# A change to a kernel

A Trainium2 kernel in Tile for eight cores. Each change is traced through the code before it is run; then its result is given, and at the end why.

## The inputs

From the reference program:

~~~python
D_MODEL = 1024
BATCH = 1
SEQ = 1024
DEPTH = 1
DEC_BATCH = 1
DEC_SEQ = 256
PAST_LEN = 128
GRID_W = 64
BLOCK = 128
WINDOW = 128
ROPE_THETA = 10000.0
EPS = 1e-6
NEG_INF = -1e30
A_HEADS = 16
A_KV = 4
A_HD = 64
A_Q = A_HEADS * A_HD
A_KVW = A_KV * A_HD
B_HEADS = 8
B_KV = 2
B_HD = 128
B_Q = B_HEADS * B_HD
B_KVW = B_KV * B_HD
IN_COLS = A_Q + 2 * A_KVW + B_Q + 2 * B_KVW
IN_SPLITS = (A_Q, A_Q + A_KVW, A_Q + 2 * A_KVW, A_Q + 2 * A_KVW + B_Q, A_Q + 2 * A_KVW + B_Q + B_KVW)
N_BRANCH = 2
PK_HEADS = 8
N_KEYS = 128
N_EXPERTS = N_KEYS * N_KEYS
PK_DIM = 256
PK_HALF = PK_DIM // 2
PK_TOPK = 16
PEER_CHUNK = 128
kernel_name = 'hybrid_window_axial_peer_encoder'
_drawn_inputs = setup_float32
def setup_float32(seed: int = 0) -> dict:
    key = jax.random.key(0)
    ks = jax.random.split(key, 20)
    f32 = jnp.float32
    D = D_MODEL
    def nrm(k, shape, scale):
        return jax.random.normal(k, shape, f32) * scale
    return {
        'x_prompt': nrm(ks[0], (BATCH, SEQ, D), 1.0),
        'x_sample': nrm(ks[1], (DEC_BATCH, DEC_SEQ, D), 1.0),
        'g_mix': 1.0 + nrm(ks[2], (DEPTH, D), 0.02),
        'w_in': nrm(ks[3], (DEPTH, D, IN_COLS), D ** -0.5),
        'w_gate': nrm(ks[4], (DEPTH, D, N_BRANCH * D), D ** -0.5),
        'b_gate': nrm(ks[5], (DEPTH, N_BRANCH * D), 0.02),
        'sink': nrm(ks[6], (DEPTH, A_HEADS), 0.5),
        'q_norm_g': 1.0 + nrm(ks[7], (DEPTH, B_HD), 0.02),
        'k_norm_g': 1.0 + nrm(ks[8], (DEPTH, B_HD), 0.02),
        'w_oa': nrm(ks[9], (DEPTH, A_Q, D), A_Q ** -0.5),
        'w_ob': nrm(ks[10], (DEPTH, B_Q, D), B_Q ** -0.5),
        'w_out': nrm(ks[11], (DEPTH, D, D), D ** -0.5),
        'g_ffn': 1.0 + nrm(ks[12], (DEPTH, D), 0.02),
        'w_query': nrm(ks[13], (DEPTH, D, PK_HEADS * PK_DIM), D ** -0.5),
        'sub_keys': nrm(ks[14], (DEPTH, PK_HEADS, 2, N_KEYS, PK_HALF), PK_HALF ** -0.5),
        'expert_u': nrm(ks[15], (DEPTH, N_EXPERTS, D), D ** -0.5),
        'expert_v': nrm(ks[16], (DEPTH, N_EXPERTS, D), PK_HEADS ** -0.5),
        'g_final': 1.0 + nrm(ks[17], (D,), 0.02),
    }
def setup_float32(seed=0):
    import zlib
    import numpy as np
    out = dict(_drawn_inputs(seed))
    spreads = {}
    factors = {'g_mix': 4.646,
     'b_gate': 8.0,
     'sink': 8.0,
     'q_norm_g': 8.0,
     'k_norm_g': 8.0,
     'g_final': 8.251,
     'g_ffn': 8.0}
    for name, (base, spread) in spreads.items():
        noise = np.random.default_rng([zlib.crc32(name.encode()), seed]).standard_normal(out[name].shape)
        drawn = base * np.exp(spread * noise) if base else spread * noise
        out[name] = __import__('jax').numpy.asarray(drawn.astype(out[name].dtype))
    for name, factor in factors.items():
        out[name] = (out[name] * factor).astype(out[name].dtype)
    return out
def setup_inputs():
    return {k: jnp.asarray(v).astype(jnp.bfloat16) for k, v in setup_float32(0).items()}
~~~

## The kernel

This version passes the check below. Parts that the changes do not touch are left out, as marked.

~~~python
from contextlib import ExitStack
import numpy as np
import concourse.bass as bass
from concourse import mybir
from concourse.kernels.custom_comms.mesh import (
    tile_mesh_allgather_device,
    tile_mesh_alltoall_device,
)
F16 = mybir.dt.float16
BF16 = mybir.dt.bfloat16
F32 = mybir.dt.float32
U16 = mybir.dt.uint16
AF = mybir.ActivationFunctionType
OP = mybir.AluOpType
AX = mybir.AxisListType
CORES = [list(range(8))]
SH8 = ("core_a", "core_b", "hbm")
EPS = 1e-6
OWN = 160
HALF = 80
COUNTS = [16, 8, 5, 4, 3, 2, 2, 2] + [1] * 8
STARTS = [sum(COUNTS[:i]) for i in range(16)]
NCAND = 50
def input_shard_spec():
    return {
        "sink": (None, SH8),
        "w_query": (None, None, SH8),
        "sub_keys": (None, SH8, None, None, None),
# ... lines 29 to 50 stand in the diff
    with es:
        _body(tc, nc, es, ins, outs)
def _body(tc, nc, es, ins, outs):
    pid = nc.sync.partition_id()
    xp, xs = ins["x_prompt"][0], ins["x_sample"][0]
    pp = es.enter_context(tc.sbuf_pool(name="persist", bufs=1))
    ps = es.enter_context(tc.psum_pool(name="ps", bufs=2))
    def PB(shape, dt=F32, name="pbig"):
        return ps.tile(shape, dt, tag="pbig", name=name)
    def PA(shape, dt=F32, name="pa"):
        return ps.tile(shape, dt, tag="pa", name=name)
    def PC(shape, dt=F32, name="pc"):
        return ps.tile(shape, dt, tag="pc", name=name)
    id16 = pp.tile([128, 128], F16, name="id16")
    nc.vector.memset(id16[:], 1.0)
    nc.gpsimd.affine_select(out=id16[:], in_=id16[:], pattern=[[-1, 128]], compare_op=OP.is_equal,
                            fill=0.0, base=0, channel_multiplier=1)
    idbf = pp.tile([128, 128], BF16, name="idbf")
    nc.vector.tensor_copy(idbf[:], id16[:])
    onesbf = pp.tile([128, 128], BF16, name="onesbf")
# ... lines 71 to 77 stand in the diff
    rgt = ExitStack()
    UT_pool = rgt.enter_context(tc.sbuf_pool(name="utp", bufs=1, side="right"))
    UT = UT_pool.tile([128, 8, 16, 128], BF16, name="UT")
    mix = ExitStack()
    hp = mix.enter_context(tc.sbuf_pool(name="hp", bufs=1))
# ... lines 83 to 149 stand in the diff
    nc.gpsimd.memset(msk[:], 0.0)
    nc.gpsimd.affine_select(out=msk[:, 0, :], in_=msk[:, 0, :], pattern=[[1, 128]], compare_op=OP.is_ge,
# ... lines 152 to 258 stand in the diff
        po = PC([128, 128], F16, name="po")
        nc.tensor.transpose(po[:], o_tok[:], id16[:])
        if t < 8:
            nc.vector.tensor_copy(dst[:, t, 0:128], po[:])
        else:
            s0 = (t - 8) * 4
            nc.vector.tensor_copy(dst[:, s0:s0 + 4, 128:160], po[:].rearrange("p (s q) -> p s q", s=4))
    def attn_b(t):
        k0, nk = (0, 8) if t < 8 else (8, 2)
        S = PB([128, 1024], name="S")
# ... lines 269 to 278 stand in the diff
        nc.vector.reciprocal(rd[:], den[:])
# ... lines 280 to 286 stand in the diff
            nc.vector.tensor_copy(PT[:, :nk, :], pT[:, :nk, :])
        po = PC([128, 128], name="pob")
        for k in range(nk):
            nc.tensor.matmul(po[:], PT[:, k, :], vb[:, k0 + k, :], start=(k == 0), stop=(k == nk - 1))
        o_tok = wk.tile([128, 128], F16, name="otb", bufs=2)
        nc.scalar.activation(out=o_tok[:], in_=po[:], func=AF.Copy, scale=rd[:])
        emit_oT(o_tok, osB, t)
    def attn_a(t):
        lo_t, hi_t = (0, 8) if t < 8 else (8, 10)
        ks = [k for k in (t - 1, t, t + 1) if lo_t <= k < hi_t]
        W = len(ks) * 128
        S = PB([128, 2, 512], name="Sa")
        for h in range(2):
            nc.tensor.matmul(S[:, h, :W], qa2[:, h, t * 128:(t + 1) * 128], kaT[:, ks[0] * 128:ks[0] * 128 + W], start=True, stop=True, skip_group_check=True)
            for z, k in enumerate(ks):
                if k != t:
                    nc.tensor.matmul(S[:, h, z * 128:(z + 1) * 128], id16[:], msk[:, 0 if k < t else 1, :], start=False,
                                     stop=True, skip_group_check=True)
# ... lines 305 to 311 stand in the diff
        nc.scalar.activation(out=es_[:], in_=es_[:], func=AF.Exp)
        for h in range(2):
            nc.scalar.activation(out=P[:, h, :W], in_=S[:, h, :W], func=AF.Exp, bias=nm[:, h:h + 1], scale=0.125, accum_out=den[:, h:h + 1])
        nc.vector.tensor_tensor(out=den[:], in0=den[:], in1=es_[:], op=OP.add)
        nc.vector.reciprocal(den[:], den[:])
        pT = PA([128, 8, 128], F16, name="pPTa")
        n = len(ks)
# ... lines 319 to 325 stand in the diff
            nc.vector.tensor_copy(PT[:, :2 * n, :], pT[:, :2 * n, :])
        po = PC([128, 128], name="poa")
        for h in range(2):
            for z, k in enumerate(ks):
                nc.tensor.matmul(po[:, h * 64:(h + 1) * 64], PT[:, h * n + z, :], va[:, k, :], start=(z == 0), stop=(z == n - 1))
        o_tok = wk.tile([128, 128], F16, name="ota", bufs=2)
# ... lines 332 to 375 stand in the diff
        pn = PC([128, n], name="pn")
        for c in range(8):
            nc.tensor.matmul(pn[:], onesbf[:], sq[:, c, :], start=(c == 0), stop=(c == 7))
        r = pool.tile([128, n], F32, name="nr")
        nc.vector.tensor_scalar(out=r[:], in0=pn[:], scalar1=1.0 / 1024, scalar2=EPS, op0=OP.mult, op1=OP.add)
        nc.scalar.activation(out=r[:], in_=r[:], func=AF.Sqrt)
        nc.vector.reciprocal(r[:], r[:])
        return r
    h2own = pp.tile([128, 8, OWN], F16, name="h2own")
    r = norm_bcast(x1T[:], OWN, hp)
    for c in range(8):
        nc.vector.scalar_tensor_tensor(out=h2own[:, c, :], in0=x1T[:, c, :], scalar=gffn[:, c:c + 1], in1=r[:], op0=OP.mult, op1=OP.mult)
    mix.close()
    vp = es.enter_context(tc.sbuf_pool(name="vp", bufs=1, reuse_waits="tile"))
    V = vp.tile([128, 16, 1024], BF16, name="V")
    ev = ins["expert_v"][0].rearrange("(j p) d -> p j d", p=128)
    act = vp.tile([128, 16, 2, 640], F16, name="act")
    rp = rgt.enter_context(tc.sbuf_pool(name="rp", bufs=1, side="right", reuse_waits="tile"))
    h2 = rp.tile([128, 8, 8, OWN], F16, name="h2")
    gsend = rp.tile([128, 8, 16, HALF], F16, name="gsend")
# ... lines 396 to 403 stand in the diff
    nc.gpsimd.iota(ja[:], pattern=[[1, 16]], base=0, channel_multiplier=0, allow_small_or_imprecise_dtypes=True)
    stt = rt.tile([128, 2, 16], F16, name="stt")
    for a in range(16):
        nc.gpsimd.memset(stt[:, 0, a:a + 1], float(STARTS[a]))
        nc.gpsimd.memset(stt[:, 1, a:a + 1], float(STARTS[a] - (STARTS[a - 1] if a else 0)))
    qT = rt.tile([128, 2, 640], F16, name="qT")
    B4 = lambda ap: ap
    def routing(hf):
        for p in range(2):
# ... lines 413 to 420 stand in the diff
        for t in range(5):
            sc = PC([128, 2, 128], name="sc")
            for p in range(2):
                nc.tensor.matmul(sc[:, p, :], qT[:, p, t * 128:(t + 1) * 128], keysT[:, p, :], start=True, stop=True)
            for p in range(2):
                rest = rt.tile([128, 128], F32, name="rest", bufs=2)
                nc.vector.max(out=v[:, t, p, 0:8], in_=sc[:, p, :])
                nc.vector.max_index(out=ix[:, t, p, 0:8], in_max=v[:, t, p, 0:8], in_values=sc[:, p, :])
                nc.vector.match_replace(out=rest[:], in_to_replace=v[:, t, p, 0:8], in_values=sc[:, p, :], imm_value=-3e38)
# ... lines 430 to 432 left out
        for a in range(8):
            n = COUNTS[a]
            nc.vector.tensor_tensor(out=cand[:, :, STARTS[a]:STARTS[a] + n], in0=v[:, :, 1, 0:n],
                                    in1=v[:, :, 0, a:a + 1].broadcast_to([128, 5, n]), op=OP.add)
        nc.vector.tensor_tensor(out=cand[:, :, 42:50], in0=v[:, :, 0, 8:16], in1=v[:, :, 1, 0:1].broadcast_to([128, 5, 8]), op=OP.add)
# ... lines 438 to 463 left out
        sa = rt.tile([128, 5, 16], F16, name="sa", bufs=1)
# ... lines 465 to 469 left out
        with nc.allow_low_precision(reason="integers below 128"):
            nc.vector.tensor_reduce(out=tr[:, :, 0, :], in_=M2[:], axis=AX.X, op=OP.add)
        for t in range(5):
            nc.gpsimd.tensor_tensor(out=M[:, t], in0=M[:, t], in1=stt[:, 1, :].unsqueeze(1).broadcast_to([128, 16, 16]), op=OP.mult)
        with nc.allow_low_precision(reason="integers below 128"):
            nc.vector.tensor_reduce(out=sa[:], in_=M[:], axis=AX.X, op=OP.add)
        nc.vector.tensor_tensor(out=sb[:], in0=pf[:], in1=sa[:], op=OP.subtract)
        for t in range(5):
            nc.vector.tensor_tensor(out=M2[:, t], in0=sb[:, t, :].unsqueeze(2).broadcast_to([128, 16, 16]),
                                    in1=ja[:].unsqueeze(1).broadcast_to([128, 16, 16]), op=OP.is_equal)
            nc.vector.tensor_tensor(out=M2[:, t], in0=M2[:, t], in1=ixf[:, t, 1, :].unsqueeze(1).broadcast_to([128, 16, 16]), op=OP.mult)
        with nc.allow_low_precision(reason="integers below 128"):
            nc.vector.tensor_reduce(out=tr[:, :, 1, :], in_=M2[:], axis=AX.X, op=OP.add)
        ts = rt.tile([16, 3, 640], F16, name="ts", tag="M", bufs=1)
        for t in range(5):
            pt = PC([16, 3, 128], F16, name="ptr")
            for f in range(3):
                nc.tensor.transpose(pt[:, f, :], tr[:, t, f, :], id16[:])
            nc.scalar.copy(ts[:, :, t * 128:(t + 1) * 128], pt[:])
        lst = rt.tile([128, 3, HALF], F16, name="lst", bufs=2)
        tile_mesh_alltoall_device(tc, lst[:], ts[:], "R k f (S t) -> S (R k) f t", replica_groups=CORES)
        return lst
    def scatter(hf, lst):
        for g in range(10):
            oh = []
            for f in range(2):
                o = rt.tile([128, 128, 8], F16, name=f"oh{f}", bufs=2)
                nc.vector.tensor_tensor(out=o[:], in0=iot[:], in1=lst[:, f, g * 8:(g + 1) * 8].unsqueeze(1).broadcast_to([128, 128, 8]), op=OP.is_equal)
# ... lines 498 to 504 stand in the diff
                    nc.tensor.matmul(pg[:, k, :], ow[:, :, q * 4 + k], oh[0][:, :, q * 4 + k], start=True, stop=True)
                tk = g * 8 + q * 4
                nc.scalar.copy(gsend[:, :, :, tk:tk + 4].rearrange("p s j t -> p t (s j)"), pg[:])
        grecv[hf] = vp.tile([128, 8, 16, HALF], F16, name="grecv")
        tile_mesh_alltoall_device(tc, grecv[hf][:], gsend[:], "R p S j t -> S p R j t", replica_groups=CORES)
    def experts_u(hf):
        for j in range(16):
            pu = PB([128, 2, 512], name="pact")
            for g in range(2):
                for c in range(8):
                    nc.tensor.matmul(pu[:, g, 0:320], UT[:, c, j, :], h2[:, g * 4:(g + 1) * 4, c, hf * HALF:(hf + 1) * HALF],
                                     start=(c == 0), stop=(c == 7))
            nc.scalar.activation(out=act[:, j, hf, :].rearrange("p (g n) -> p g n", g=2), in_=pu[:, :, 0:320], func=AF.Gelu)
    def weight(hf):
        for j in range(16):
            a = act[:, j, hf, :].rearrange("p (r t) -> p r t", r=8)
            nc.vector.tensor_tensor(out=a, in0=a, in1=grecv[hf][:, :, j, :], op=OP.mult)
    def experts_v(hf):
        osend = fp.tile([128, 8, 8, HALF], F16, name="osend")
        orecv = fp.tile([128, 8, 8, HALF], F16, name="orecv")
        for d in range(8):
            po = PB([128, 2, 512], name="pvo")
            for j in range(16):
                for g in range(2):
                    nc.tensor.matmul(po[:, g, 0:320], V[:, j, d * 128:(d + 1) * 128], act[:, j, hf, g * 320:(g + 1) * 320],
# ... lines 530 to 539 left out
    def finish(hf, orecv):
        t0 = hf * HALF
        pr = PB([128, 2, 512], name="pred")
        for g in range(2):
            for r_ in range(8):
                nc.tensor.matmul(pr[:, g, 0:320], id16[:], orecv[:, r_, g * 4:(g + 1) * 4, :], start=(r_ == 0), stop=(r_ == 7))
        x2 = fp.tile([128, 8, HALF], F32, name="x2")
        nc.vector.tensor_tensor(out=x2[:].rearrange("p (g c) t -> p g c t", g=2), in0=pr[:, :, 0:320].rearrange("p g (c t) -> p g c t", c=4),
                                in1=x1T[:, :, t0:t0 + HALF].rearrange("p (g c) t -> p g c t", g=2), op=OP.add)
        r = norm_bcast(x2[:], HALF, fp)
        y = fp.tile([128, 8, HALF], BF16, name="y")
        for c in range(8):
            nc.vector.scalar_tensor_tensor(out=y[:, c, :], in0=x2[:, c, :], scalar=gfin[:, c:c + 1], in1=r[:], op0=OP.mult, op1=OP.mult)
        py = PA([HALF, 8, 128], BF16, name="py")
        for c in range(8):
            nc.tensor.transpose(py[:, c, :], y[:, c, :], idbf[:])
        ys = fp.tile([HALF, 1024], BF16, name="ys")
        nc.vector.tensor_copy(ys[:].rearrange("p (c n) -> p c n", c=8), py[:])
        ya = fp.tile([HALF, 8, 1024], BF16, name="ya")
        tile_mesh_allgather_device(tc, ya[:], ys[:], "R p d -> S p R d", replica_groups=CORES)
        op = outs[0][0].rearrange("(r t) d -> t r d", r=8)
        if hf == 0:
            nc.sync.dma_start(out=op[0:80], in_=ya[:])
        else:
# ... lines 564 to 569 stand in the diff
    weight(0)
    experts_u(1)
    scatter(1, l1)
    rgt.close()
    fp = es.enter_context(tc.sbuf_pool(name="fp", bufs=1, side="right", reuse_waits="tile"))
    finish(0, experts_v(0))
    weight(1)
    finish(1, experts_v(1))
~~~

## The check

Each version is built for the chip and then run in the instruction-level simulator with its race detector on. The run must end, and the outputs must be finite and agree with the reference within bounds. A version can fail by a data race, a semaphore race, a deadlock, NaN or inf, wrong values, a read of memory that it has not written, or a refusal by the build. The simulator fills memory that was never written with NaN and refuses most reads of bytes that still belong to an earlier tile. Tile gives a tile its slot at its first write; tiles of one tag take their slots in the order in which the code first writes them, while other ready work may be reordered; a deadlock over slots is found when the kernel is built.

## Change 1, to the kernel above

~~~diff
--- before.py
+++ after.py
@@ -29,22 +29,23 @@
         "expert_u": (None, SH8, None),
         "expert_v": (None, SH8, None),
     }
-def _rope_tables():
-    inv32 = 10000.0 ** (-np.arange(0, 64, 2, dtype=np.float32) / 64)
-    pos = np.arange(1024, dtype=np.float32)
-    row, col = np.floor(pos / 64), pos % 64
-    def cs(p):
-        ang = p[:, None] * inv32[None, :]
-        return np.cos(ang), np.sin(ang)
-    ca, sa = cs(pos)
-    cr, sr = cs(row)
-    cc, sc = cs(col)
-    c_a = np.concatenate([ca, ca], 1)
-    s_a = np.concatenate([-sa, sa], 1)
-    c_b = np.concatenate([cr, cr, cc, cc], 1)
-    s_b = np.concatenate([-sr, sr, -sc, sc], 1)
-    t = np.concatenate([c_a, s_a, c_b, s_b], 1).astype(np.float16)
-    return np.ascontiguousarray(t.reshape(8, 128, 384).transpose(1, 0, 2))
+def _core_tables():
+    inv = 10000.0 ** (-np.arange(0, 64, 2, dtype=np.float32) / 64)
+    f = inv[np.arange(128) % 32]
+    lo = (np.arange(128) // 32) % 2 == 0
+    out = np.zeros((8, 128, 4 * OWN + 256), np.float32)
+    for r in range(8):
+        pos = np.concatenate([r * 128 + np.arange(128), r * 32 + np.arange(32)]).astype(np.float32)
+        ang_a = f[:, None] * pos[None, :]
+        rc = np.where(np.arange(128)[:, None] < 64, np.floor(pos / 64)[None, :], (pos % 64)[None, :]).astype(np.float32)
+        ang_b = f[:, None] * rc
+        sg = np.where(lo, 1.0, -1.0)[:, None]
+        out[r, :, :4 * OWN] = np.concatenate([np.cos(ang_a), np.sin(ang_a) * sg, np.cos(ang_b), np.sin(ang_b) * sg], 1)
+        i = np.arange(128)
+        out[r, i, 4 * OWN + (i ^ 32)] = 1.0
+        par = (r // 2) % 2
+        out[r, par * 64 + i % 64, 4 * OWN + 128 + i] = 1.0
+    return out.astype(np.float16)
 def kernel(tc, ins, outs):
     nc = tc.nc
     es = ExitStack()
@@ -71,7 +72,7 @@
     nc.vector.memset(onesbf[:], 1.0)
     mhalf = pp.tile([128, 2], F32, name="mhalf")
     nc.vector.memset(mhalf[:], -0.5)
-    vecs = pp.tile([128, 40], F32, name="vecs")
+    vecs = pp.tile([128, 42], F32, name="vecs")
     x1T = pp.tile([128, 8, OWN], F32, name="x1T")
     wq = pp.tile([128, 8, 256], BF16, name="wq")
     keysT = pp.tile([128, 2, 128], BF16, name="keysT")
@@ -83,67 +84,45 @@
     wk = mix.enter_context(tc.sbuf_pool(name="wk", bufs=2))
     ph1 = ExitStack()
     p1 = ph1.enter_context(tc.sbuf_pool(name="p1", bufs=1))
-    xt = []
-    win = p1.tile([128, 8, 640], BF16, name="win")
+    x_op = p1.tile([128, 1024], BF16, name="x_op")
+    x_os = p1.tile([32, 1024], BF16, name="x_os")
+    nc.sync.dma_start(out=x_op[:], in_=xp[bass.ds(pid * 128, 128), :])
+    nc.sync.dma_start(out=x_os[:], in_=xs[bass.ds(pid * 32, 32), :])
+    tconst = nc.inline_tensor(_core_tables(), name="core_tbl")
+    ctb = hp.tile([128, 4 * OWN + 256], F16, name="ctb")
+    nc.sync.dma_start(out=ctb[:], in_=tconst[bass.ds(pid, 1), :, :].rearrange("o p n -> (o p) n"))
+    win = p1.tile([128, 8, 3072], BF16, name="win")
     w_in = ins["w_in"][0].rearrange("(c p) n -> p c n", p=128)
-    def load_x(t):
-        x_t = p1.tile([128, 1024], BF16, name="x_t", bufs=4)
-        src = xp[t * 128:(t + 1) * 128, :] if t < 8 else xs[(t - 8) * 128:(t - 7) * 128, :]
-        nc.sync.dma_start(out=x_t[:], in_=src)
-        return x_t
-    xt.append(load_x(0))
-    kva, kvb = pid // 2, pid // 4
-    for off, n, dst in ((pid * 128, 128, 0), (kva * 64 + 1024, 64, 384), (pid * 128 + 1536, 128, 128),
-                        (kvb * 128 + 2560, 128, 256), (kva * 64 + 1280, 64, 448), (kvb * 128 + 2816, 128, 512)):
-        nc.sync.dma_start(out=win[:, :, dst:dst + n], in_=w_in[:, :, bass.ds(off, n)])
-    vrow = p1.tile([40, 128], BF16, name="vrow", bufs=1)
-    for nm, r0, k in (("g_mix", 0, 8), ("g_ffn", 8, 8), ("b_gate", 24, 16)):
-        nc.scalar.dma_start(out=vrow[r0:r0 + k, :], in_=ins[nm][0].rearrange("(k p) -> k p", p=128))
-    nc.scalar.dma_start(out=vrow[16:24, :], in_=ins["g_final"].rearrange("(k p) -> k p", p=128))
-    xt.append(load_x(1))
-    tbl = p1.tile([128, 8, 384], F16, name="tbl")
-    tconst = nc.inline_tensor(_rope_tables(), name="rope_tbl")
-    nc.scalar.dma_start(out=tbl[:], in_=tconst[:, :, :])
-    qkg = p1.tile([128, 2, 2, 128], BF16, name="qkg", bufs=1)
-    for i, nm in enumerate(("q_norm_g", "k_norm_g")):
-        g = ins[nm]
-        nc.scalar.dma_start(out=qkg[:, i, 0, :], in_=g.broadcast_to([128, 128]))
-        for u in range(2):
-            for lh in range(2):
-                nc.scalar.dma_start(
-                    out=qkg[:, i, 1, u * 64 + lh * 32:u * 64 + lh * 32 + 32],
-                    in_=g[:, u * 64 + (1 - lh) * 32:u * 64 + (1 - lh) * 32 + 32].broadcast_to([128, 32]))
-    snk = p1.tile([128, 2], BF16, name="snk", bufs=1)
-    nc.scalar.dma_start(out=snk[:], in_=ins["sink"].broadcast_to([128, 2]))
-    for t in range(2, 4):
-        xt.append(load_x(t))
-    xo_p = p1.tile([128, 1024], BF16, name="xo_p")
-    xo_s = p1.tile([32, 1024], BF16, name="xo_s")
-    for t in range(4, 10):
-        xt.append(load_x(t))
-    nc.sync.dma_start(out=xo_p[:], in_=xp[bass.ds(pid * 128, 128), :])
-    nc.sync.dma_start(out=xo_s[:], in_=xs[bass.ds(pid * 32, 32), :])
-    nc.sync.dma_start(out=wq[:], in_=ins["w_query"][0].rearrange("(c p) n -> p c n", p=128))
-    ky = wk.tile([128, 2, 128], BF16, name="ky", bufs=1)
-    nc.sync.dma_start(out=ky[:], in_=ins["sub_keys"][0, 0].rearrange("s n d -> n s d"))
-    pv = PC([128, 40], BF16, name="pv")
-    nc.tensor.transpose(pv[:], vrow[:], idbf[:40, :40])
+    vrow = p1.tile([42, 128], BF16, name="vrow")
+    for nm, r0, k in (("g_mix", 0, 8), ("g_ffn", 8, 8), ("b_gate", 24, 16), ("q_norm_g", 40, 1), ("k_norm_g", 41, 1)):
+        nc.gpsimd.dma_start(out=vrow[r0:r0 + k, :], in_=ins[nm][0].rearrange("(k p) -> k p", p=128))
+    nc.gpsimd.dma_start(out=vrow[16:24, :], in_=ins["g_final"].rearrange("(k p) -> k p", p=128))
+    for lo, n in ((2560, 512), (1536, 512), (2048, 512), (1024, 512), (0, 512), (512, 512)):
+        nc.sync.dma_start(out=win[:, :, lo:lo + n], in_=w_in[:, :, lo:lo + n])
+    snk = p1.tile([128, 2], BF16, name="snk")
+    nc.gpsimd.dma_start(out=snk[:], in_=ins["sink"].broadcast_to([128, 2]))
+    wgd = ins["w_gate"][0].rearrange("(c p) n -> p c n", p=128)
+    def load_wg(q):
+        wg = wk.tile([128, 8, 512], BF16, name="wg", bufs=2)
+        nc.sync.dma_start(out=wg[:], in_=wgd[:, :, q * 512:q * 512 + 512])
+        return wg
+    wgs = [load_wg(0), load_wg(1)]
+    pv = PC([128, 42], BF16, name="pv")
+    nc.tensor.transpose(pv[:], vrow[:], idbf[:42, :42])
     nc.vector.tensor_copy(vecs[:], pv[:])
     gmix, gffn, gfin, bgate = vecs[:, 0:8], vecs[:, 8:16], vecs[:, 16:24], vecs[:, 24:40]
-    win16 = p1.tile([128, 8, 640], F16, name="win16")
-    for c in range(8):
-        nc.vector.tensor_scalar(out=win16[:, c, :], in0=win[:, c, :], scalar1=gmix[:, c:c + 1], scalar2=None, op0=OP.mult)
-    Ct = p1.tile([128, 8, 448], F16, name="Ct")
-    St = p1.tile([128, 8, 448], F16, name="St")
-    for d in (0, 64, 384):
-        nc.gpsimd.tensor_copy(Ct[:, :, d:d + 64], tbl[:, :, 0:64])
-        nc.gpsimd.tensor_copy(St[:, :, d:d + 64], tbl[:, :, 64:128])
+    hb = hp.tile([128, 16], F32, name="hb")
+    nc.vector.tensor_scalar(out=hb[:], in0=bgate, scalar1=0.5, scalar2=None, op0=OP.mult)
+    cA, sA_, cB, sB_ = (ctb[:, i * OWN:(i + 1) * OWN] for i in range(4))
+    swap = ctb[:, 4 * OWN:4 * OWN + 128]
+    seld = ctb[:, 4 * OWN + 128:4 * OWN + 256]
+    tq = hp.tile([128, 2, 2, OWN], F16, name="tq")
     for i in range(2):
-        d = 128 + i * 128
-        nc.gpsimd.tensor_tensor(out=Ct[:, :, d:d + 128], in0=tbl[:, :, 128:256],
-                                in1=qkg[:, i, 0, :].unsqueeze(1).broadcast_to([128, 8, 128]), op=OP.mult)
-        nc.gpsimd.tensor_tensor(out=St[:, :, d:d + 128], in0=tbl[:, :, 256:384],
-                                in1=qkg[:, i, 1, :].unsqueeze(1).broadcast_to([128, 8, 128]), op=OP.mult)
+        for z in range(2):
+            nc.vector.tensor_scalar(out=tq[:, i, z, :], in0=(cB, sB_)[z], scalar1=vecs[:, 40 + i:41 + i], scalar2=None, op0=OP.mult)
+    epsb = hp.tile([128, 2], F32, name="epsb")
+    nc.vector.memset(epsb[:, 0:1], 128 * EPS)
+    nc.vector.memset(epsb[:, 1:2], EPS)
     nsink = hp.tile([128, 2], F32, name="nsink")
     nc.gpsimd.tensor_scalar(out=nsink[:], in0=snk[:], scalar1=-1.0, scalar2=None, op0=OP.mult)
     msk = hp.tile([128, 2, 128], BF16, name="msk")
@@ -152,107 +131,164 @@
                             fill=-1e30, base=0, channel_multiplier=-1)
     nc.gpsimd.affine_select(out=msk[:, 1, :], in_=msk[:, 1, :], pattern=[[-1, 128]], compare_op=OP.is_ge,
                             fill=-1e30, base=0, channel_multiplier=1)
+    hT_own = hp.tile([128, 8, OWN], F16, name="hT_own")
+    xT_own = hp.tile([128, 8, OWN], F32, name="xT_own")
+    parts = ((x_op, 128, 0), (x_os, 32, 128))
+    for x_o, n, o in parts:
+        sq = p1.tile([128, 1024], BF16, name="sqj", bufs=2)
+        ssq = p1.tile([128, 1], F32, name="ssq", bufs=2)
+        rs = p1.tile([128, 1], F32, name="rs", bufs=2)
+        nc.scalar.activation(out=sq[:n, :], in_=x_o[:], func=AF.Square, accum_out=ssq[:n, :])
+        nc.gpsimd.tensor_scalar(out=ssq[:n, :], in0=ssq[:n, :], scalar1=1.0 / 1024, scalar2=EPS, op0=OP.mult, op1=OP.add)
+        nc.gpsimd.tensor_tensor(out=rs[:n, :], in0=ssq[:n, :], in1=mhalf[:n, 0:1], op=OP.pow)
+        xh = p1.tile([128, 1024], F16, name="xh", bufs=2)
+        nc.vector.tensor_scalar(out=xh[:n, :], in0=x_o[:], scalar1=rs[:n, :], scalar2=None, op0=OP.mult)
+        pT = PA([128, 8, 128], F16, name="pT")
+        for c in range(8):
+            nc.tensor.transpose(pT[:, c, :n], xh[:n, c * 128:(c + 1) * 128], id16[:n, :n])
+        nc.vector.tensor_tensor(out=hT_own[:, :, o:o + n], in0=pT[:, :, :n], in1=gmix.unsqueeze(2).broadcast_to([128, 8, n]), op=OP.mult)
+    snd = {k: p1.tile([128, 8, 3, OWN], F16, name="snd" + k) for k in "ab"}
+    rcv = {k: hp.tile([128, 8, 3, OWN], F16, name="rcv" + k) for k in "ab"}
+    def pair(col):
+        pj = PA([128, 2, OWN], name="pj")
+        for k in range(2):
+            for c in range(8):
+                nc.tensor.matmul(pj[:, k, :], win[:, c, col + k * 128:col + (k + 1) * 128], hT_own[:, c, :], start=(c == 0), stop=(c == 7))
+        return pj
+    def rope(pj, co, si):
+        t12 = p1.tile([128, 2, 2, OWN], F16, name="t12", bufs=3)
+        for z, tb in enumerate((co, si)):
+            nc.vector.tensor_tensor(out=t12[:, z], in0=pj[:], in1=tb.unsqueeze(1).broadcast_to([128, 2, OWN]), op=OP.mult)
+        pr = PB([128, 2, OWN], name="prope")
+        nc.tensor.matmul(pr[:].rearrange("p k t -> p (k t)"), id16[:], t12[:, 0].rearrange("p k t -> p (k t)"), start=True, stop=False)
+        nc.tensor.matmul(pr[:].rearrange("p k t -> p (k t)"), swap, t12[:, 1].rearrange("p k t -> p (k t)"), start=False, stop=True)
+        return pr
+    def headnorm(pj, i):
+        sq = p1.tile([128, 2, OWN], BF16, name="sqh", bufs=2)
+        nc.scalar.activation(out=sq[:], in_=pj[:], func=AF.Square)
+        pss = PC([128, 2, OWN], name="pss")
+        nc.tensor.matmul(pss[:].rearrange("p k t -> p (k t)"), onesbf[:], sq[:].rearrange("p k t -> p (k t)"), start=True, stop=True)
+        r = p1.tile([128, 2, OWN], F32, name="rh", bufs=2)
+        nc.scalar.activation(out=r[:], in_=pss[:], func=AF.Sqrt, scale=(1.0 if i == 0 else 1.0 / 128), bias=epsb[:, i:i + 1])
+        nc.vector.reciprocal(r[:], r[:])
+        return r
+    def spread(dst):
+        nc.gpsimd.tensor_copy(dst[:, :, 1:4, :], dst[:, :, 0:1, :].broadcast_to([128, 2, 3, OWN]))
+    def kv_view(k, z):
+        return snd[k].rearrange("p (m d) z t -> p m d z t", m=2)[:, :, :, z, :]
+    def branch_b():
+        pj = pair(2560)
+        r = headnorm(pj, 1)
+        pr = rope(pj, tq[:, 1, 0, :], tq[:, 1, 1, :])
+        nc.vector.tensor_tensor(out=kv_view("b", 1)[:, :, 0, :], in0=pr[:], in1=r[:], op=OP.mult)
+        spread(kv_view("b", 1))
+        pj = pair(2816)
+        nc.scalar.copy(kv_view("b", 2)[:, :, 0, :], pj[:])
+        spread(kv_view("b", 2))
+        for g in range(4):
+            pj = pair(1536 + g * 256)
+            r = headnorm(pj, 0)
+            pr = rope(pj, tq[:, 0, 0, :], tq[:, 0, 1, :])
+            nc.vector.tensor_tensor(out=snd["b"][:, 2 * g:2 * g + 2, 0, :], in0=pr[:], in1=r[:], op=OP.mult)
+        f = lambda t: t.rearrange("p s z t -> p s (z t)")
+        tile_mesh_alltoall_device(tc, f(rcv["b"]), f(snd["b"]), replica_groups=CORES)
+    def branch_a():
+        pj = pair(1024)
+        pr = rope(pj, cA, sA_)
+        nc.scalar.copy(kv_view("a", 1)[:, :, 0, :], pr[:])
+        spread(kv_view("a", 1))
+        pj = pair(1280)
+        nc.scalar.copy(kv_view("a", 2)[:, :, 0, :], pj[:])
+        spread(kv_view("a", 2))
+        for g in range(4):
+            pj = pair(g * 256)
+            pr = rope(pj, cA, sA_)
+            nc.scalar.copy(snd["a"][:, 2 * g:2 * g + 2, 0, :], pr[:])
+        f = lambda t: t.rearrange("p s z t -> p s (z t)")
+        tile_mesh_alltoall_device(tc, f(rcv["a"]), f(snd["a"]), replica_groups=CORES)
+    branch_b()
+    branch_a()
+    for x_o, n, o in parts:
+        pT2 = PA([128, 8, 128], BF16, name="pT2")
+        for c in range(8):
+            nc.tensor.transpose(pT2[:, c, :n], x_o[:n, c * 128:(c + 1) * 128], idbf[:n, :n])
+        nc.vector.tensor_copy(xT_own[:, :, o:o + n], pT2[:, :, :n])
+    ph1.close()
+    rA, rB = rcv["a"], rcv["b"]
+    qsb = hp.tile([128, 2, 8, 32], F16, name="qsb")
+    vb = hp.tile([128, 10, 128], F16, name="vb")
+    for i, z in enumerate((0, 2)):
+        nc.gpsimd.tensor_copy(qsb[:, i], rB[:, :, z, 128:160])
+    qsf = qsb[:].rearrange("p i r t -> p i (r t)")
+    for lo, n in ((0, 8), (8, 2)):
+        pvt = PA([128, 8, 128], F16, name="pvt")
+        for k in range(n):
+            nc.tensor.transpose(pvt[:, k, :], rB[:, k, 2, 0:128] if lo == 0 else qsf[:, 1, k * 128:(k + 1) * 128], id16[:])
+        nc.scalar.copy(vb[:, lo:lo + n, :], pvt[:, :n, :])
     qa2 = hp.tile([128, 2, 1280], F16, name="qa2")
     nc.gpsimd.memset(qa2[:], 0.0)
     kaT = hp.tile([128, 1280], F16, name="kaT")
-    qbT = hp.tile([128, 1280], F16, name="qbT")
-    kbT = hp.tile([128, 1280], F16, name="kbT")
     va = hp.tile([128, 10, 64], F16, name="va")
-    vb = hp.tile([128, 10, 128], F16, name="vb")
-    def rnorm(x_ap, n, out_name, parts=128):
-        sq = p1.tile([128, 1024], BF16, name="sqj", bufs=1)
-        ssq = wk.tile([128, 1], F32, name="ssq", bufs=4)
-        nc.scalar.activation(out=sq[:parts, :], in_=x_ap, func=AF.Square, accum_out=ssq[:parts, :])
-        rs = wk.tile([128, 1], F32, name="rs", bufs=4)
-        nc.gpsimd.tensor_scalar(out=ssq[:parts, :], in0=ssq[:parts, :], scalar1=1.0 / 1024, scalar2=EPS, op0=OP.mult, op1=OP.add)
-        nc.gpsimd.tensor_tensor(out=rs[:parts, :], in0=ssq[:parts, :], in1=mhalf[:parts, 0:1], op=OP.pow)
-        return rs
-    for t in range(10):
-        x_t = xt[t]
-        rs = rnorm(x_t[:], 1024, "x")
-        xh = p1.tile([128, 1024], F16, name="xh", bufs=2)
-        nc.vector.tensor_scalar(out=xh[:], in0=x_t[:], scalar1=rs[:], scalar2=None, op0=OP.mult)
-        pT = PA([128, 8, 128], F16, name="pT")
-        for c in range(8):
-            nc.tensor.transpose(pT[:, c, :], xh[:, c * 128:(c + 1) * 128], id16[:])
-        hT = p1.tile([128, 8, 128], F16, name="hT", bufs=2)
-        if t % 2:
-            nc.scalar.copy(hT[:], pT[:])
+    def heads_a():
+        for h in range(2):
+            p0 = h * 64
+            nc.vector.tensor_copy(qa2[p0:p0 + 64, h, 0:1024].rearrange("p (r t) -> p r t", r=8), rA[p0:p0 + 64, :, 0, 0:128])
+            nc.vector.tensor_copy(qa2[p0:p0 + 64, h, 1024:1280].rearrange("p (r t) -> p r t", r=8), rA[p0:p0 + 64, :, 0, 128:160])
+        for g in range(3):
+            pk = PC([128, 512], name="pka")
+            n = 512 if g < 2 else 256
+            src = rA[:, 4 * g:4 * g + 4, 1, 0:128] if g < 2 else rA[:, :, 1, 128:160]
+            nc.tensor.matmul(pk[:, :n], seld, src, start=True, stop=True)
+            nc.vector.tensor_copy(kaT[:, g * 512:g * 512 + n], pk[:, :n])
+        vsa = wk.tile([128, 8, 32], F16, name="vsa", bufs=1)
+        nc.gpsimd.tensor_copy(vsa[:], rA[:, :, 2, 128:160])
+        vsf = vsa[:].rearrange("p r t -> p (r t)")
+        for lo, n in ((0, 8), (8, 2)):
+            pva = PC([128, 8, 64], name="pva")
+            for k in range(n):
+                nc.tensor.matmul(pva[:, k, :], rA[:, k, 2, 0:128] if lo == 0 else vsf[:, k * 128:(k + 1) * 128], seld[:, 0:64], start=True, stop=True)
+            nc.scalar.copy(va[:, lo:lo + n, :], pva[:, :n, :])
+    gates = hp.tile([128, 16, OWN], F16, name="gates")
+    def gate(q):
+        wg = wgs[q]
+        for m in range(q * 4, q * 4 + 4):
+            pg = PC([128, OWN], name="pg")
+            for c in range(8):
+                nc.tensor.matmul(pg[:], wg[:, c, (m % 4) * 128:(m % 4 + 1) * 128], hT_own[:, c, :], start=(c == 0), stop=(c == 7))
+            nc.scalar.activation(out=gates[:, m, :], in_=pg[:], func=AF.Tanh, scale=0.5, bias=hb[:, m:m + 1])
+    for q in range(4):
+        if q >= 2:
+            wgs.append(load_wg(q))
+        gate(q)
+    eu = ins["expert_u"][0].rearrange("(j p) d -> j p d", p=128)
+    uts = []
+    def load_ut(j):
+        ut = wk.tile([128, 1024], BF16, name="ut", bufs=4)
+        nc.sync.dma_start(out=ut[:], in_=eu[j])
+        uts.append(ut)
+    def trans_u(j):
+        pu = PA([128, 8, 128], BF16, name="pu")
+        for c in range(8):
+            nc.tensor.transpose(pu[:, c, :], uts[j][:, c * 128:(c + 1) * 128], idbf[:])
+        if j % 2:
+            nc.scalar.copy(UT[:, :, j, :], pu[:])
         else:
-            nc.vector.tensor_copy(hT[:], pT[:])
-        pj = PB([128, 1024], name="pj")
-        for c in range(8):
-            nc.tensor.matmul(pj[:, 0:512], hT[:, c, :], win16[:, c, 0:512], start=(c == 0), stop=(c == 7))
-        for c in range(8):
-            nc.tensor.matmul(pj[:, 512:640], hT[:, c, :], win16[:, c, 512:640], start=(c == 0), stop=(c == 7))
-        pos = t % 8
-        ss2 = wk.tile([128, 2], F32, name="ss2", bufs=3)
-        sq2 = p1.tile([128, 128], BF16, name="sq2", bufs=2)
-        for i in range(2):
-            nc.scalar.activation(out=sq2[:], in_=pj[:, 128 + i * 128:256 + i * 128], func=AF.Square, accum_out=ss2[:, i:i + 1])
-        nc.scalar.copy(va[:, t, :], pj[:, 448:512])
-        nc.scalar.copy(vb[:, t, :], pj[:, 512:640])
-        r2 = wk.tile([128, 2], F32, name="r2", bufs=3)
-        nc.gpsimd.tensor_scalar(out=ss2[:, 0:1], in0=ss2[:, 0:1], scalar1=1.0, scalar2=128 * EPS, op0=OP.mult, op1=OP.add)
-        nc.gpsimd.tensor_scalar(out=ss2[:, 1:2], in0=ss2[:, 1:2], scalar1=1.0 / 128, scalar2=EPS, op0=OP.mult, op1=OP.add)
-        nc.gpsimd.tensor_tensor(out=r2[:], in0=ss2[:], in1=mhalf[:], op=OP.pow)
-        dg = p1.tile([128, 2, 128], F16, name="dg", bufs=2)
-        for i in range(2):
-            nc.vector.tensor_scalar(out=dg[:, i, :], in0=id16[:], scalar1=r2[:, i:i + 1], scalar2=None, op0=OP.mult)
-        tt = p1.tile([128, 2, 512], F16, name="tt", bufs=2)
-        pjv = pj[:, 0:448].rearrange("p (u l f) -> p u l f", u=7, l=2)
-        stv = St[:, pos, :].rearrange("p (u l f) -> p u l f", u=7, l=2)
-        ctv = Ct[:, pos, :]
-        t2v = tt[:, 1, 0:448].rearrange("p (u l f) -> p u l f", u=7, l=2)
-        nc.vector.tensor_tensor(out=tt[:, 0, 0:448], in0=pj[:, 0:448], in1=ctv, op=OP.mult)
-        for lh in range(2):
-            nc.vector.tensor_tensor(out=t2v[:, :, lh, :], in0=pjv[:, :, 1 - lh, :], in1=stv[:, :, lh, :], op=OP.mult)
-        nc.gpsimd.tensor_copy(tt[:, :, 448:512], tt[:, :, 384:448])
-        pq = PC([128, 4, 128], name="pq")
-        sl = slice(t * 128, (t + 1) * 128)
-        for k, (lo, r) in enumerate(((0, id16[:]), (384, id16[:]), (128, dg[:, 0, :]), (256, dg[:, 1, :]))):
-            for z in range(2):
-                nc.tensor.matmul(pq[:, k, :], tt[:, z, lo:lo + 128], r, start=(z == 0), stop=(z == 1))
-        nc.scalar.copy(qa2[0:64, 0, sl], pq[0:64, 0, :])
-        nc.vector.tensor_copy(qa2[64:128, 1, sl], pq[64:128, 0, :])
-        nc.scalar.copy(kaT[:, sl], pq[:, 1, :])
-        nc.vector.tensor_copy(qbT[:, sl], pq[:, 2, :])
-        nc.scalar.copy(kbT[:, sl], pq[:, 3, :])
-    xT_own = hp.tile([128, 8, OWN], F32, name="xT_own")
-    hT_own = hp.tile([128, 8, OWN], F16, name="hT_own")
-    for x_o, n, o in ((xo_p, 128, 0), (xo_s, 32, 128)):
-        rs = rnorm(x_o[:], 1024, "o", parts=n)
-        xh = p1.tile([128, 1024], F16, name="xh", bufs=2)
-        nc.vector.tensor_scalar(out=xh[:n, :], in0=x_o[:], scalar1=rs[:n, :], scalar2=None, op0=OP.mult)
-        pT = PA([128, 8, 128], F16, name="pT")
-        for c in range(8):
-            nc.tensor.transpose(pT[:, c, :n], xh[:n, c * 128:(c + 1) * 128], id16[:n, :n])
-        nc.vector.tensor_tensor(out=hT_own[:, :, o:o + n], in0=pT[:, :, :n], in1=gmix.unsqueeze(2).broadcast_to([128, 8, n]), op=OP.mult)
-        pT2 = PA([128, 8, 128], BF16, name="pT2")
-        for c in range(8):
-            nc.tensor.transpose(pT2[:, c, :n], x_o[:n, c * 128:(c + 1) * 128], idbf[:n, :n])
-        nc.vector.tensor_copy(xT_own[:, :, o:o + n], pT2[:, :, :n])
-    gates = hp.tile([128, 16, OWN], F16, name="gates")
-    wgd = ins["w_gate"][0].rearrange("(c p) n -> p c n", p=128)
-    for m in range(16):
-        if m % 4 == 0:
-            wg = wk.tile([128, 8, 512], BF16, name="wg", bufs=2)
-            nc.sync.dma_start(out=wg[:], in_=wgd[:, :, m * 128:m * 128 + 512])
-        pg = PA([128, OWN], name="pg")
-        for c in range(8):
-            nc.tensor.matmul(pg[:], wg[:, c, (m % 4) * 128:(m % 4 + 1) * 128], hT_own[:, c, :], start=(c == 0), stop=(c == 7))
-        nc.scalar.activation(out=gates[:, m, :], in_=pg[:], func=AF.Sigmoid, bias=bgate[:, m:m + 1])
+            nc.vector.tensor_copy(UT[:, :, j, :], pu[:])
+    wpool = mix.enter_context(tc.sbuf_pool(name="wpool", bufs=1, reuse_waits="tile"))
+    woa = wpool.tile([128, 8, 1024], BF16, name="woa")
+    wob = wpool.tile([128, 8, 1024], BF16, name="wob")
+    wout = wpool.tile([128, 8, 1024], BF16, name="wout")
+    for j in range(4):
+        load_ut(j)
+    for tl, nm in ((wob, "w_ob"), (woa, "w_oa"), (wout, "w_out")):
+        nc.sync.dma_start(out=tl[:], in_=ins[nm][0].rearrange("(c p) n -> p c n", p=128))
+    nc.sync.dma_start(out=wq[:], in_=ins["w_query"][0].rearrange("(c p) n -> p c n", p=128))
+    ky = wk.tile([128, 2, 128], BF16, name="ky", bufs=1)
+    nc.sync.dma_start(out=ky[:], in_=ins["sub_keys"][0, 0].rearrange("s n d -> n s d"))
     pk = PC([128, 2, 128], BF16, name="pk")
     for s in range(2):
         nc.tensor.transpose(pk[:, s, :], ky[:, s, :], idbf[:])
     nc.vector.tensor_copy(keysT[:], pk[:])
-    ph1.close()
-    wpool = mix.enter_context(tc.sbuf_pool(name="wpool", bufs=1, reuse_waits="tile"))
-    woa = wpool.tile([128, 8, 1024], BF16, name="woa")
-    wob = wpool.tile([128, 8, 1024], BF16, name="wob")
-    wout = wpool.tile([128, 8, 1024], BF16, name="wout")
-    for tl, nm in ((woa, "w_oa"), (wob, "w_ob"), (wout, "w_out")):
-        nc.sync.dma_start(out=tl[:], in_=ins[nm][0].rearrange("(c p) n -> p c n", p=128))
     osA = hp.tile([128, 8, OWN], F16, name="osA")
     osB = hp.tile([128, 8, OWN], F16, name="osB")
     def emit_oT(o_tok, dst, t):
@@ -269,10 +305,13 @@
         W = nk * 128
         for j in range(0, W, 512):
             w = min(512, W - j)
-            nc.tensor.matmul(S[:, j:j + w], qbT[:, t * 128:(t + 1) * 128], kbT[:, k0 * 128 + j:k0 * 128 + j + w], start=True, stop=True)
+            if t < 8:
+                nc.tensor.matmul(S[:, j:j + w], rB[:, t, 0, 0:128], rB[:, j // 128:j // 128 + 4, 1, 0:128], start=True, stop=True)
+            else:
+                nc.tensor.matmul(S[:, 0:256], qsf[:, 0, (t - 8) * 128:(t - 7) * 128], rB[:, :, 1, 128:160], start=True, stop=True)
         nm = wk.tile([128, 1], F32, name="nmb", bufs=3)
         nc.vector.tensor_reduce(out=nm[:], in_=S[:, :W], axis=AX.X, op=OP.max, negate=True)
-        P = wk.tile([128, 1024], F16, name="Pb", bufs=2)
+        P = wk.tile([128, 1024], F16, name="Pb", tag="P", bufs=3)
         den = wk.tile([128, 1], F32, name="denb", bufs=3)
         nc.scalar.activation(out=P[:, :W], in_=S[:, :W], func=AF.Exp, bias=nm[:], accum_out=den[:])
         rd = wk.tile([128, 1], F32, name="rdb", bufs=3)
@@ -280,7 +319,7 @@
         pT = PA([128, 8, 128], F16, name="pPT")
         for k in range(nk):
             nc.tensor.transpose(pT[:, k, :], P[:, k * 128:(k + 1) * 128], id16[:])
-        PT = wk.tile([128, 8, 128], F16, name="PTb", bufs=2)
+        PT = wk.tile([128, 8, 128], F16, name="PTb", tag="PT", bufs=3)
         if t % 2:
             nc.scalar.copy(PT[:, :nk, :], pT[:, :nk, :])
         else:
@@ -305,7 +344,7 @@
         nm = wk.tile([128, 2], F32, name="nma", bufs=3)
         nc.vector.tensor_reduce(out=nm[:], in_=S[:, :, :W], axis=AX.X, op=OP.max)
         nc.vector.scalar_tensor_tensor(out=nm[:], in0=nm[:], scalar=-0.125, in1=nsink[:], op0=OP.mult, op1=OP.min)
-        P = wk.tile([128, 2, 384], F16, name="Pa", bufs=2)
+        P = wk.tile([128, 2, 512], F16, name="Pa", tag="P", bufs=3)
         den = wk.tile([128, 2], F32, name="dena", bufs=3)
         es_ = wk.tile([128, 2], F32, name="esa", bufs=3)
         nc.gpsimd.tensor_tensor(out=es_[:], in0=nm[:], in1=nsink[:], op=OP.subtract)
@@ -319,7 +358,7 @@
         for h in range(2):
             for z in range(n):
                 nc.tensor.transpose(pT[:, h * n + z, :], P[:, h, z * 128:(z + 1) * 128], id16[:])
-        PT = wk.tile([128, 6, 128], F16, name="PTa", bufs=2)
+        PT = wk.tile([128, 8, 128], F16, name="PTa", tag="PT", bufs=3)
         if t % 2:
             nc.scalar.copy(PT[:, :2 * n, :], pT[:, :2 * n, :])
         else:
@@ -332,44 +371,38 @@
         for h in range(2):
             nc.scalar.activation(out=o_tok[:, h * 64:(h + 1) * 64], in_=po[:, h * 64:(h + 1) * 64], func=AF.Copy, scale=den[:, h:h + 1])
         emit_oT(o_tok, osA, t)
-    for t in range(10):
-        attn_a(t)
     orA = hp.tile([128, 8, OWN], F16, name="orA")
     orB = hp.tile([128, 8, OWN], F16, name="orB")
-    tile_mesh_alltoall_device(tc, orA[:], osA[:], replica_groups=CORES)
     for t in range(10):
         attn_b(t)
     tile_mesh_alltoall_device(tc, orB[:], osB[:], replica_groups=CORES)
-    eu = ins["expert_u"][0].rearrange("(j p) d -> j p d", p=128)
+    heads_a()
+    for t in range(10):
+        attn_a(t)
+    tile_mesh_alltoall_device(tc, orA[:], osA[:], replica_groups=CORES)
     for j in range(16):
-        ut = wk.tile([128, 1024], BF16, name="ut", bufs=3)
-        nc.sync.dma_start(out=ut[:], in_=eu[j])
-        pu = PA([128, 8, 128], BF16, name="pu")
-        for c in range(8):
-            nc.tensor.transpose(pu[:, c, :], ut[:, c * 128:(c + 1) * 128], idbf[:])
-        if j % 2:
-            nc.scalar.copy(UT[:, :, j, :], pu[:])
-        else:
-            nc.vector.tensor_copy(UT[:, :, j, :], pu[:])
+        if j + 4 < 16:
+            load_ut(j + 4)
+        trans_u(j)
     mg = hp.tile([128, 8, OWN], F16, name="mg")
-    mga = hp.tile([128, 8, OWN], F16, name="mga")
+    mga = hp.tile([128, 8, OWN], F32, name="mga")
+    for m in range(8):
+        pb = PC([128, OWN], name="pyb")
+        for c in range(8):
+            nc.tensor.matmul(pb[:], wob[:, c, m * 128:(m + 1) * 128], orB[:, c, :], start=(c == 0), stop=(c == 7))
+        nc.vector.scalar_tensor_tensor(out=mga[:, m, :], in0=gates[:, 8 + m, :], scalar=1.0, in1=pb[:], op0=OP.add, op1=OP.mult)
     for m in range(8):
         pa = PA([128, OWN], name="pya")
         for c in range(8):
             nc.tensor.matmul(pa[:], woa[:, c, m * 128:(m + 1) * 128], orA[:, c, :], start=(c == 0), stop=(c == 7))
-        nc.vector.tensor_tensor(out=mga[:, m, :], in0=pa[:], in1=gates[:, m, :], op=OP.mult)
-    for m in range(8):
-        pb = PC([128, OWN], name="pyb")
-        for c in range(8):
-            nc.tensor.matmul(pb[:], wob[:, c, m * 128:(m + 1) * 128], orB[:, c, :], start=(c == 0), stop=(c == 7))
-        yb = wk.tile([128, OWN], F32, name="yb", bufs=2)
-        nc.vector.tensor_tensor(out=yb[:], in0=pb[:], in1=gates[:, 8 + m, :], op=OP.mult)
-        nc.vector.tensor_tensor(out=mg[:, m, :], in0=yb[:], in1=mga[:, m, :], op=OP.add)
+        ya_ = wk.tile([128, OWN], F32, name="yat", bufs=2)
+        nc.vector.scalar_tensor_tensor(out=ya_[:], in0=gates[:, m, :], scalar=1.0, in1=pa[:], op0=OP.add, op1=OP.mult)
+        nc.vector.tensor_tensor(out=mg[:, m, :], in0=ya_[:], in1=mga[:, m, :], op=OP.add)
     for m in range(8):
         po = PA([128, OWN], name="pout")
         for c in range(8):
             nc.tensor.matmul(po[:], wout[:, c, m * 128:(m + 1) * 128], mg[:, c, :], start=(c == 0), stop=(c == 7))
-        nc.vector.tensor_tensor(out=x1T[:, m, :], in0=po[:], in1=xT_own[:, m, :], op=OP.add)
+        nc.vector.scalar_tensor_tensor(out=x1T[:, m, :], in0=po[:], scalar=0.5, in1=xT_own[:, m, :], op0=OP.mult, op1=OP.add)
     def norm_bcast(src, n, pool):
         sq = pool.tile([128, 8, n], BF16, name="nsq")
         nc.scalar.activation(out=sq[:], in_=src, func=AF.Square)
@@ -396,8 +429,11 @@
     grecv = [None, None]
     rt = es.enter_context(tc.sbuf_pool(name="rt", bufs=1, reuse_waits="tile"))
     tile_mesh_allgather_device(tc, h2[:], h2own[:], "R p c t -> S p R c t", replica_groups=CORES)
-    for j0 in range(0, 16, 4):
-        nc.sync.dma_start(out=V[:, j0:j0 + 4, :], in_=ev[:, j0:j0 + 4, :])
+    first = []
+    def load_v():
+        for j0 in range(0, 16, 4):
+            d = nc.sync.dma_start(out=V[:, j0:j0 + 4, :], in_=ev[:, j0:j0 + 4, :])
+            tc.add_manual_dep(d.ins, first[0].ins.name, mybir.DependencyInfo(mybir.DependencyClass.Sync, mybir.DependencyReason.DATA), reason="after the gather")
     iot = rt.tile([128, 128, 8], F16, name="iot")
     nc.gpsimd.iota(iot[:], pattern=[[1, 128], [0, 8]], base=0, channel_multiplier=0, allow_small_or_imprecise_dtypes=True)
     ja = rt.tile([128, 16], F16, name="ja")
@@ -413,8 +449,8 @@
             pq = PB([128, 2, 512], name="pqr")
             for g in range(2):
                 for c in range(8):
-                    nc.tensor.matmul(pq[:, g, 0:320], wq[:, c, p * 128:(p + 1) * 128],
-                                     h2[:, g * 4:(g + 1) * 4, c, hf * HALF:(hf + 1) * HALF], start=(c == 0), stop=(c == 7))
+                    first.append(nc.tensor.matmul(pq[:, g, 0:320], wq[:, c, p * 128:(p + 1) * 128],
+                                     h2[:, g * 4:(g + 1) * 4, c, hf * HALF:(hf + 1) * HALF], start=(c == 0), stop=(c == 7)))
             nc.scalar.copy(qT[:, p, :].rearrange("p (g n) -> p g n", g=2), pq[:, :, 0:320])
         v = rt.tile([128, 5, 2, 16], F32, name="v", bufs=2)
         ix = rt.tile([128, 5, 2, 16], U16, name="ix", bufs=2)
@@ -498,7 +534,7 @@
                 oh.append(o)
             wb = lst[:, 2, g * 8:(g + 1) * 8].unsqueeze(1).broadcast_to([128, 128, 8])
             ow = rt.tile([128, 128, 8], F16, name="ohw", bufs=2)
-            nc.gpsimd.tensor_tensor(out=ow[:], in0=oh[1][:], in1=wb, op=OP.mult)
+            (nc.gpsimd if g % 3 == 0 else nc.vector).tensor_tensor(out=ow[:], in0=oh[1][:], in1=wb, op=OP.mult)
             for q in range(2):
                 pg = PC([128, 4, 128], name="pgs")
                 for k in range(4):
@@ -564,6 +600,7 @@
             nc.sync.dma_start(out=op[80:128], in_=ya[0:48])
             nc.sync.dma_start(out=outs[1][0].rearrange("(r t) d -> t r d", r=8), in_=ya[48:80])
     l0 = routing(0)
+    load_v()
     experts_u(0)
     scatter(0, l0)
     l1 = routing(1)
~~~

### Trace

1. The hunks in order.
   - `_core_tables` replaces `_rope_tables`: [8,128,896], one row per core.
   - `vecs` grows to 42 columns.
   - `p1` now holds `x_op`, `x_os` and a `win` of [128,8,3072]; `ctb`, `hb`, `tq` and `epsb` are new in `hp`; `wg` is prefetched.
   - Projections run on own tokens only. They fill `snd`, and two alltoalls fill `rcv`.
   - `heads_a`, `gate`, `load_ut` and `trans_u` are new.
   - `attn_b` reads `rB` and `qsf`. Tags `P` and `PT` are shared with bufs=3.
   - Branch B runs before branch A. Gates become tanh, with 0.5 applied at the end.
   - `load_v` follows `routing(0)` with a manual dependency.
   - Every third `ow` multiply stays on gpsimd; the rest go to vector.

2. Tables. `swap` has a 1 at [i, i^32], so output i receives `t12[:, 1]` at row i^32.
   - For i=0 the source is row 32, where `sg` is -1: -x[32]·sin. For i=32 it is +x[0]·sin. These are the signs of the removed `[-sa, sa]`.
   - Rows 0..63 of branch B use floor(pos/64) and rows 64..127 use pos%64, as `cr, cr, cc, cc` did. i^32 never crosses 64.
   - Sample positions are r*32..r*32+31, covering 0..255, which is what `pos = t % 8` gave tiles 8 and 9.

3. Does the norm gain land on the right element? `tq` multiplies row j by g[j] before the swap, so the swapped term carries g[i^32]. The old `qkg[:, i, 1, ...]` held exactly that swapped gain. The head norm is per token, so applying `r` after rope commutes. For q the scale is 1.0 with bias 128·EPS, which keeps the 1/sqrt(128); for k it is 1/128 with EPS. Both match the removed `ss2` lines.

4. `vrow` rows 40 and 41 are written by the gpsimd DMAs of `q_norm_g` and `k_norm_g`. Rows 0..15, 16..23 and 24..39 come from the others, so all 42 rows are written before `nc.tensor.transpose(pv[:], vrow[:], idbf[:42, :42])`. `pid` comes from nc.sync, and every DMA indexed by it is issued on nc.sync.

5. Head mapping.
   - In `branch_b`, pair chunk m goes to destinations 4m..4m+3 through `"p (m d) z t"`. Core 5 gets kv head 1, the old `pid // 4`.
   - In `branch_a` a chunk holds two 64-wide heads. Core 5 gets chunk 1, heads 2 and 3; `par = (5//2)%2 = 0` picks head 2, the old `pid // 2`.
   - `seld` repeats that half on output rows 0..63 and 64..127, so `kaT` serves both halves of the zero-padded `qa2`.
   - Query loops g=0..3 write slots 0..7 at z=0; k and v fill z=1 and z=2. At z=1 and z=2, d=0 is written by vector or scalar and d=1..3 by `spread`. Every byte of `snd` is therefore written before the alltoall.

6. Attention indices.
   - At t=0, j=0 the moving operand is `rB[:, 0:4, 1, 0:128]`, 512 columns; at j=512 it is sources 4..7.
   - At t=9, W=256 gives one trip: `qsf[:, 0, 128:256]` against 8×32 sample keys.
   - `qsb` index 1 is z=2, the values, used by the `pvt` transposes. `vb` tiles 0..7 and 8..9 are both filled.
   - `heads_a` fills `kaT` 0:512, 512:1024 and 1024:1280, and `va` 0:8 and 8:10.

7. PSUM. `pbig` is at most 4 KiB per slot, two slots; `pa` and `pc` are 2 KiB, two slots each: 4+2+2 = 8 banks. `pj` holds two accumulation groups in one bank. The Trainium skill's PSUM page says a start clears the bits of the whole bank; k=0 finishes its eight matmuls before k=1 starts, and nothing later adds to k=0. In `prope` the two matmuls form one group over all 320 columns. Bank conflicts between engines are covered by Tile's same-bank ordering.

8. Operand legality. `kv_view` multiplies take `pr` from PSUM and `r` from SBUF. The `mga`, `ya_` and `x1T` lines each have one PSUM tensor. Gpsimd copies touch `snd`, `qsb` and `vsa`, all in SBUF. BF16 weights against F16 activations already occur in the gate matmul.

9. Could the `ut` ring deadlock? Four loads fill four slots. At j=0 `load_ut(4)` stands ahead of `trans_u(0)`, and its write needs slot 0 back. That load sits on sync, while `trans_u(0)` needs only `ut` 0 and a `pa` slot; its transposes and copy run on PE and vector or scalar, so they can proceed and free slot 0. At j=11 the load is 15; from j=12 there is none. For `wg`, `load_wg(2)` is written after `gate(0)` and `gate(1)`. Both rings drain.

10. Space, by peak.
    - `p1`: `win` 49152, `snd` 15360, the rest about 20400: about 84900 bytes.
    - `hp` eventually about 65500, `wk` about 41000, `persist` about 13200, `UT` 32768.
    - With `wpool` (49152) in place of `p1` the sum is about 201600, below the roughly 212992 usable.
    - If every later tile of `hp` and `wk` were reserved beside `p1`, the sum would be about 237400, which does not fit.
    - Tiles such as `gates`, `osA`, `mga`, `P` and `ut` are first written after `ph1.close()`, and a slot is given at first write. Whether their pools reserve beside `p1` is not shown on the printed lines, and the Trainium skill does not say. This stays an open risk toward a refusal.

11. Gates. sigmoid(x) = 0.5(1+tanh(x/2)); `hb` halves the bias, `scalar=1.0, op0=OP.add` forms 1+tanh, and `scalar=0.5` on `pout` restores the factor. `mg` in F16 is doubled, far from overflow. `mga` in F32 only adds precision.

12. `P` slots: [128,1024] and [128,2,512] are both 2048 bytes, and transposes read only the columns that the Exp wrote (`:W` per head). `PT` likewise reads only 2n or nk blocks, all copied first.

13. `load_v`: `first[0]` is the first routing matmul, appended before `load_v()` is called. The edge ties each V load to it, and no routing instruction reads V. `V` is read only in `experts_v`, after the load. No cycle appears.

14. Reuse of `p1`. `wpool` takes its bytes after `ph1.close()`. `snd` is read by the alltoalls and `x_op` by the `pT2` transposes, both written before the close, so releases cover them. `rcv` lives in `hp`, which stays open through attention.

15. Weighing. No printed line gives wrong indices, an unwritten read or a wait cycle. The riskiest new access is the read of `rcv` by attention under the new packing; the `kv_view` writes with `spread` and the query writes fill every slot and close it. The remaining doubt is SBUF room around `win`. The forecast is a pass, with a build refusal for space as the main alternative.

Verdict before the run: it passes the check (chance of passing: 66 in 100).

### Result

The version was refused by the build.

~~~text
ValueError: Not enough space for pool "p1" with 82.90625 kb per partition, max_allocated=0 in MemoryType.SB. There was 59.0625 kb per partition left
Pool allocated at kernel.py:106
~~~

## Trying a fix

Step 10's open space risk is the fault: `p1` needs 82.90625 KiB (84896 bytes) and 59.0625 KiB (60480) are left. A repair must save 24416 bytes. `win` takes 49152; three rotating 512-column chunks take 24576, leaving `p1` at 60320, while every projection stays intact.

~~~diff
--- before.py
+++ after.py
@@ -92,5 +92,5 @@
     ctb = hp.tile([128, 4 * OWN + 256], F16, name="ctb")
     nc.sync.dma_start(out=ctb[:], in_=tconst[bass.ds(pid, 1), :, :].rearrange("o p n -> (o p) n"))
-    win = p1.tile([128, 8, 3072], BF16, name="win")
+    wins = {}
     w_in = ins["w_in"][0].rearrange("(c p) n -> p c n", p=128)
     vrow = p1.tile([42, 128], BF16, name="vrow")
@@ -99,5 +99,6 @@
     nc.gpsimd.dma_start(out=vrow[16:24, :], in_=ins["g_final"].rearrange("(k p) -> k p", p=128))
     for lo, n in ((2560, 512), (1536, 512), (2048, 512), (1024, 512), (0, 512), (512, 512)):
-        nc.sync.dma_start(out=win[:, :, lo:lo + n], in_=w_in[:, :, lo:lo + n])
+        wins[lo] = p1.tile([128, 8, n], BF16, name="win", bufs=3)
+        nc.sync.dma_start(out=wins[lo][:], in_=w_in[:, :, lo:lo + n])
     snk = p1.tile([128, 2], BF16, name="snk")
     nc.gpsimd.dma_start(out=snk[:], in_=ins["sink"].broadcast_to([128, 2]))
@@ -151,8 +152,10 @@
     rcv = {k: hp.tile([128, 8, 3, OWN], F16, name="rcv" + k) for k in "ab"}
     def pair(col):
+        win = wins[col // 512 * 512]
+        o = col % 512
         pj = PA([128, 2, OWN], name="pj")
         for k in range(2):
             for c in range(8):
-                nc.tensor.matmul(pj[:, k, :], win[:, c, col + k * 128:col + (k + 1) * 128], hT_own[:, c, :], start=(c == 0), stop=(c == 7))
+                nc.tensor.matmul(pj[:, k, :], win[:, c, o + k * 128:o + (k + 1) * 128], hT_own[:, c, :], start=(c == 0), stop=(c == 7))
         return pj
     def rope(pj, co, si):
~~~

`p1` becomes 60320 bytes, 160 below the room reported. The chunks load in the order in which `branch_b` and `branch_a` use them, so the fourth load waits only for the pairs at 2560 and 2816, whose other inputs are loaded earlier or on gpsimd; the ring drains. Each pair stays within one chunk. The risks left are faults that the refusal hid: another pool's room, or the new collectives. Chance of passing: 73 in 100.

The patched version passed the check.

The run confirms that `p1`, recounted at 60320 bytes, fits in the 60480 left, that the ring of three `win` chunks drains, and that the check passes; the patched version was not run on a chip. The patch cures the fault. It gives up having all six chunk loads outstanding at once: the last three wait for a slot. All six projection chunks remain. `p1` keeps 160 bytes spare, and `UT` still occupies 32768 bytes long before `trans_u` writes it.

## Why change 1 failed

The message prints `p1` at the total of its tags: a pool is placed whole. The room left shows the same for the pools already open. Of the roughly 212992 usable bytes 60480 are left, so about 152512 are taken, and step 10's full totals for `hp`, `wk`, `persist` and `UT` add up to about 152500. `hp` and `wk` therefore count beside `p1` with the tiles that they first write after `ph1.close()`, and `utp` counts with `UT`.

The kernel before the change held `UT` just as early. It was protected by a smaller `p1`, about 70400 bytes, and by an `hp` without `rcv` and `ctb`.

On a chip. The build refuses this version, so no program exists and nothing reaches a chip.

The trace in hindsight. Step 10 held the answer and left it open. It found that with every later tile of `hp` and `wk` reserved beside `p1` "the sum would be about 237400, which does not fit", some 24400 over 212992, almost exactly the shortage. It then weighed against this that "a slot is given at first write". That rule says when a tile takes a slot of its pool; it does not make the pool's extent grow.

The printed code pointed the other way. `wpool` is entered only after `ph1.close()`, and `vp` only after `mix.close()`, so space changes hands by opening and closing pools. `hp` and `wk` are opened before `p1` on the same side and go on creating tiles after it closes. `utp` is opened before all three and holds its bytes throughout the life of `p1`.

Step 15 should have ranked the refusal first, since step 10's sum passed the limit by far more than its rounding. The patched version showed no second fault behind the refusal.

To carry over. When a change enlarges a pool with a short life, add up every pool open at that moment at its full total (each tag's largest tile times its bufs, later tiles included). Count too any pool opened early for a tile written much later.
